# Two-layer block with pooling, windowed, dilated and latent attention

A Trainium2 kernel in Tile, and a series of changes to it. Each change is traced through the code, then its result is given.

The kernel runs two residual layers over 1024 tokens: the first mixes pooled and windowed-attention branches, the second dilated and latent attention. In the projections each fp32 operand is split into a high and a low `F32R` part, so that TensorE takes three matmuls per product; ScalarE and VectorE empty PSUM and make the split parts. At build time `Flow` steps generator lanes by priority, a lower number first, and by estimated event times, and that sets the order of the code. Rings such as `R.W`, `R.pp`, `R.P` and `R.T` count buffers for this ordering only. Tile adds the real waits, and gives slots per tag ("c", "P", "ph", "pl", "H", "t") in the order of first writes.

## The inputs

The reference program's inputs, by name, type and shape:

~~~text
x: float32 [1, 1024, 1024]
w_in: float32 [1, 1024, 2304]
pool_w: float32 [1, 4, 128, 128]
pool_scale: float32 [1, 512]
attn_sinks: float32 [1, 8]
w_out: float32 [1, 1024, 1024]
norm_pre: float32 [1, 1024]
norm_post: float32 [1, 1024]
positions_2: int32 [1, 1024]
attn_norm_g_2: float32 [1, 1024]
w_in_2: float32 [1, 1024, 8096]
b_gate_2: float32 [1, 2048]
mla_q_norm_g_2: float32 [1, 256]
mla_kv_norm_g_2: float32 [1, 128]
w_uq_2: float32 [1, 256, 768]
w_ukv_2: float32 [1, 128, 1024]
w_o_mla_2: float32 [1, 512, 1024]
w_o_dil_2: float32 [1, 512, 1024]
w_out_2: float32 [1, 1024, 1024]
final_norm_g_2: float32 [1024]
~~~

## The kernel

This version passes the check below. Parts that the changes do not touch are left out, as marked.

~~~python
from contextlib import ExitStack
import concourse.bass as bass
import concourse.tile as tile
from concourse import mybir
from concourse._compat import with_exitstack
F32 = mybir.dt.float32
F32R = mybir.dt.float32r
I32 = mybir.dt.int32
AF = mybir.ActivationFunctionType
ALU = mybir.AluOpType
PSUM = bass.MemoryType.PSUM
S = 1024
D = 1024
EPS = 1e-6
KT = 8
C_D1 = 0
C_W = 256
C_M2 = 640
C_IC = 768
C_FREQ = 832
C_ID = 833
C_N = 961
BIG = 1e30
# ... lines 24 to 57 left out
):
# ... lines 59 to 61 left out
    pool = lambda name, bufs, **k: ctx.enter_context(tc.tile_pool(name=name, bufs=bufs, **k))
# ... lines 63 to 75 left out
    def share_banks(s, o, t):
        nonlocal psS, psO, psT
        banks.close()
        psS = banks.enter_context(tc.tile_pool(name="psS", bufs=s, space=PSUM))
        psO = banks.enter_context(tc.tile_pool(name="psO", bufs=o, space=PSUM))
        if t:
            psT = banks.enter_context(tc.tile_pool(name="psT", bufs=t, space=PSUM))
    share_banks(2, 2, 2)
    first = ExitStack()
    xp = first.enter_context(tc.tile_pool(name="xp", bufs=1, side="right"))
    x0 = [xp.tile([128, D], F32, name=f"x{t}") for t in range(4)]
    x0 += [cp.tile([128, D], F32, tag="c", name=f"x{t}") for t in range(4, 8)]
    cc = cst.tile([128, C_ID], F32, name="cc")
    nc.sync.dma_start(x0[0], x[0:128, :])
    idt = cst.tile([128, 128], F32, name="idt")
    nc.sync.dma_start(idt, consts[:, C_ID:C_ID + 128])
    ident = idt
    mhalf = cst.tile([128, 4], F32, name="mhalf")
    nc.gpsimd.memset(mhalf, -0.5)
    def C(name="c", dt=F32):
        return cp.tile([128, 1024], dt, tag="c", name=name)
    def sub_lo(eng, lo, src, hi):
        eng.tensor_tensor(out=lo, in0=src, in1=hi.bitcast(F32), op=ALU.subtract)
    def raw_w():
        return wraw_p.tile([128, KT, 128], F32, tag="wraw", name="wraw")
    def split_w(raw, kt=KT, n=128):
        wh = wts.tile([128, KT, 128], F32R, tag="whi", name="whi")[:, :kt, :n]
        wl = wts.tile([128, KT, 128], F32R, tag="wlo", name="wlo")[:, :kt, :n]
# ... lines 104 to 116 left out
    def tokens(half):
        return slice(512 * half, 512 * half + 512)
    def proj_half(w, h, half, kt=KT, ps=None):
        if ps is None:
            ps = pp.tile([128, 512], F32, tag="pp", name="pp")
# ... lines 122 to 128 left out
    def rstd_of(ss, n):
        shape = list(ss.shape)
        ms = sm.tile(shape, F32, tag="ms", name="ms")
        nc.vector.tensor_scalar(out=ms, in0=ss, scalar1=1.0 / n, scalar2=EPS, op0=ALU.mult, op1=ALU.add)
        rs = sm.tile(shape, F32, tag="rs", name="rs")
        nc.gpsimd.tensor_tensor(out=rs, in0=ms, in1=mhalf[:, :shape[1]], op=ALU.pow)
        return rs
    def new_H():
        return (hp.tile([128, KT, S], F32R, tag="H", name="Hh"), hp.tile([128, KT, S], F32R, tag="H", name="Hl"))
    def flat(ap):
        return ap.rearrange("p a b -> p (a b)")
    class Ev:
        def __init__(self, t=None):
            self.t = t
    class Max:
        def __init__(self, *evs):
            self.evs = evs
        @property
        def t(self):
            ts = [e.t for e in self.evs]
            return None if None in ts else max(ts)
    class Of:
        def __init__(self, f):
            self.f = f
        @property
        def t(self):
            return self.f()
    class Ring:
        def __init__(self, n):
            self.q = [Ev(0.0) for _ in range(n)]
        @property
        def t(self):
            return min((e.t for e in self.q if e.t is not None), default=None)
        def free(self):
            return sum(e.t is not None for e in self.q)
        def take(self):
            i = min((e.t, i) for i, e in enumerate(self.q) if e.t is not None)[1]
            self.q[i] = Ev()
            return self.q[i]
    class Flow:
        HOP, SLACK = 0.15, 0.7
        def __init__(self):
            self.now, self.lanes, self.idle = 0.0, [], []
            self.busy = dict(a=[], v=[], g=[])
# ... lines 173 to 187 left out
        def chain(self, *ops, at=None):
            t = self.now + 0.2 if at is None else at
            for e, us in ops:
                t = self.op(e, us, t + self.HOP) if e in self.busy else t + us
            return t
        def load(self, us=4.0):
            return Ev(self.chain(("a", 1.05), ("v", 1.3), at=self.now + us))
        def add(self, gen, prio):
            lane = [prio, gen, ()]
            self.step(lane)
            if lane[2] is not None:
                self.lanes.append(lane)
                self.lanes.sort(key=lambda l: l[0])
            return lane
        def step(self, lane):
            lane[2] = next(lane[1], None)
        def run(self, *until):
            while any(l[2] is not None for l in until):
                best = None
                for lane in self.lanes:
                    ts = [e.t for e in lane[2]]
                    if None in ts:
                        continue
                    at = max(ts, default=0.0)
                    at += self.SLACK if at > 0.0 else 0.0
                    if at <= self.now:
                        best = (self.now, lane)
                        break
                    if best is None or at < best[0]:
                        best = (at, lane)
                if best is None:
                    raise RuntimeError("nothing can go on: " + ", ".join(f"{l[0]} {l[1].__name__} {l[1].gi_frame.f_lineno} {[e.t for e in l[2]]}" for l in self.lanes))
                at, lane = best
                if at > self.now:
                    self.idle.append((self.now, at))
                    self.now = at
                self.step(lane)
                if lane[2] is None:
                    self.lanes.remove(lane)
                self.between()
    F = Flow()
    class R:
        pp, W = Ring(2), Ring(3)
        kept = 0
    class Item:
        def __init__(self, loads, parts):
            self.loads, self.parts = loads, parts
            self.w, self.ready, self.slots = [], [], []
    class Work(list):
        @property
        def t(self):
            return 0.0 if self else None
    stream = Work()
    current = []
    def ahead():
        for it in current + stream:
            while len(it.w) < len(it.loads):
                if R.W.free() <= R.kept:
                    return
                it.slots.append(R.W.take())
                it.w.append(it.loads[len(it.w)]())
                it.ready.append(F.load())
    F.between = ahead
    def stream_lane():
        while True:
            yield (stream,)
            it = stream.pop(0)
            current[:] = [it]
            for i, (n, rhs, evac, need) in enumerate(it.parts):
                yield (R.pp, Of(lambda: it.ready[n].t if n < len(it.ready) else None)) + tuple(need)
                slot = R.pp.take()
                ps = pp.tile([128, 512], F32, tag="pp", name="pp")
                yield from paced(ps, [((it.w[n][0][:, k], it.w[n][1][:, k]), r) for k, r in enumerate(rhs) if r])
                slot.t = evac(ps)
                for m in {p[0] for p in it.parts[:i + 1]} - {p[0] for p in it.parts[i + 1:]}:
                    if it.slots[m].t is None:
                        it.slots[m].t = F.now
            for s in it.slots:
                if s.t is None:
                    s.t = F.now
    pace = [None]
    allowed = Of(lambda: 0.0 if pace[0] is None or pace[0] >= 1 else None)
    def paced(ps, pairs):
        for _ in mm3_lane(ps, pairs):
            yield (allowed,)
            if pace[0] is not None:
                pace[0] -= 1
    def mm3_lane(ps, pairs, cols=512):
        n = len(pairs)
        for i, ((lh, ll), (rh, rl)) in enumerate(pairs):
            if i:
                yield ()
# ... lines 280 to 286 left out
    def at(us):
        return Ev(F.now + us)
    def once(f, *need):
        yield need
        f()
    class Head:
        def __init__(self, smm, v, tiles, keys, mask, begin, dest, ready, vready, init=None, fill=(), after=None, end=None, scale=0.125):
            self.__dict__.update(locals())
            self.P = []
            self.Pev, self.Pfree = [Ev(), Ev()], [None, None]
            self.sdone, self.vdone = Ev(), Ev()
            self.groups, width = [], 513
            self.last, self.until = {}, {}
            for c, qs in enumerate(keys):
                w = 128 * len(qs)
                if width + w > 512:
                    self.groups.append([])
                    width = 0
                self.groups[-1].append(c)
                width += w
                for (i, _) in qs:
                    self.last[i // 4] = (c, i)
                    self.until[i // 4] = len(self.groups) - 1
            self.parts = [None] * len(self.groups)
            self.gev = [Ev() for _ in self.groups]
            self.gslot = [None] * len(self.groups)
    def score_lane(heads):
        for hd in heads:
            yield (hd.ready[0],)
            hd.begin(hd)
            nm = sm.tile([128, 8], F32, tag="nm", name="nm")
            for half in range(2):
                yield (R.P, hd.ready[half])
                hd.Pfree[half] = R.P.take()
                P = P_p.tile([128, 4, 256], F32, tag="P", name="P")
# ... lines 322 to 325 left out
                for j in range(2):
                    yield (R.S,)
                    slot = R.S.take()
                    ps = psS.tile([128, 2, 256], F32, tag="s", name="pss")
# ... lines 330 to 353 left out
    def turn_lane(heads):
        for hd in heads:
            for n, group in enumerate(hd.groups):
                halves = {i // 4 for c in group for (i, _) in hd.keys[c]}
                yield (R.T, R.pt) + tuple(hd.Pev[b] for b in halves)
                slot, hd.gslot[n] = R.T.take(), R.pt.take()
                ps = psT.tile([128, 512], F32, tag="t", name="pst")
                ph = pt_p.tile([128, 512], F32R, tag="ph", name="ph")
                pl = pt_p.tile([128, 512], F32R, tag="pl", name="pl")
                w, hd.parts[n] = 0, []
                for c in group:
                    hd.parts[n].append((c, ph, pl, w))
                    for (i, p0) in hd.keys[c]:
                        nc.tensor.transpose(ps[:, w:w + 128], hd.P[i // 4][:, i % 4, p0:p0 + 128], ident)
                        F.mm(1, 128)
                        w += 128
                for b in range(2):
                    if hd.until[b] == n:
                        hd.Pfree[b].t = F.now
                nc.scalar.copy(ph[:, :w], ps[:, :w])
                sub_lo(nc.vector, pl[:, :w], ps[:, :w], ph[:, :w])
                slot.t = hd.gev[n].t = F.chain(("a", 0.6), ("v", 0.7))
    def value_lane(heads):
        for hd in heads:
            o, slots, opened = [None, None], [None, None], set()
            for n in range(len(hd.groups)):
                yield (hd.gev[n], hd.vready)
                for (c, ph, pl, cols) in hd.parts[n]:
                    runs = []
                    for x, (i, _) in enumerate(hd.keys[c]):
                        if runs and runs[-1][0] // 4 == i // 4 and runs[-1][0] + runs[-1][2] == i:
                            runs[-1][2] += 1
                        else:
                            runs.append([i, x, 1])
                    for (i, x, w) in runs:
                        b = i // 4
                        if o[b] is None:
                            yield (R.O,)
                            slots[b] = R.O.take()
                            o[b] = psO.tile([128, 512], F32, tag="o", name="pso")
                        q0 = 128 * (i % 4)
                        for part in (ph, pl):
                            nc.tensor.matmul(
                                o[b][:, q0:q0 + 128 * w], hd.v(c), part[:, cols + 128 * x:cols + 128 * (x + w)],
                                start=b not in opened, stop=(part is pl and hd.last[b] == (c, i + w - 1)),
                                skip_group_check=True)
                            opened.add(b)
                        F.mm(2, 128 * w)
                    for b in range(2):
                        if hd.last[b][0] == c:
                            t = ot_p.tile([128, 512], F32, tag="ot", name="ot")[0:64]
                            nc.scalar.copy(t, o[b][64:128])
                            hd.dest(hd, b, o[b][0:64], t)
                            slots[b].t = t_end = F.chain(("a", 0.6), ("v", 0.9))
                hd.gslot[n].t = F.now
            hd.vdone.t = t_end
            if hd.end:
                hd.end(hd)
    def V_lane(vt, v, ready, done):
        for a in range(2):
            yield (R.T, ready)
            slot = R.T.take()
            ps = psT.tile([128, 4, 2, 64], F32, tag="t", name="pst")
            for j in range(4):
                t = 4 * a + j
                nc.tensor.transpose(flat(ps[:, j]), vt[:, 128 * t:128 * t + 128], ident)
            F.mm(4, 128)
            hi = v[:, 4 * a:4 * a + 4, :, 0]
            nc.scalar.copy(hi, ps)
            sub_lo(nc.vector, v[:, 4 * a:4 * a + 4, :, 1], ps, hi)
            slot.t = F.chain(("a", 0.6), ("v", 0.7))
        done.t = slot.t
    cs_d = tc.dram_tile([3, 32, S], F32, name="cs_d")
    def rope_tables():
        ts = [pt_p.tile([128, 512], F32, tag=tag, name="rp").rearrange("p (a b) -> p a b", a=2) for tag in ("ph", "pl", "ph", "pl", "ph")]
        free = [t[:, i] for t in ts for i in range(2)]
        pi = free.pop().bitcast(I32)
        for c in range(4):
            nc.sync.dma_start(pi[32 * c:32 * c + 32], positions[0, 256 * c:256 * c + 256].partition_broadcast(32))
        a, a2, p, r, f = (free.pop() for _ in range(5))
        a1 = free.pop()
        V = nc.vector
        V.tensor_copy(out=a, in_=pi)
        V.tensor_scalar(out=a, in0=a, scalar1=cc[:, C_FREQ:C_FREQ + 1], scalar2=None, op0=ALU.mult)
        V.tensor_copy(out=a1.bitcast(F32R), in_=a)
        sub_lo(V, a2, a, a1)
        parts = turn_parts()
        def less_round(dst, src, magic):
            V.tensor_scalar(out=r, in0=src, scalar1=magic, scalar2=magic, op0=ALU.add, op1=ALU.subtract)
            V.tensor_tensor(out=dst, in0=src, in1=r, op=ALU.subtract)
        MAGIC = 1.5 * 2.0 ** 23
        first = True
        for (v, n) in ((a2, 3), (a1, 4), (a2, 2), (a1, 3), (a2, 1), (a1, 2), (a2, 0), (a1, 1), (a1, 0)):
            V.tensor_scalar(out=p, in0=v, scalar1=parts[n], scalar2=None, op0=ALU.mult)
            if n == 0:
                less_round(p, p, MAGIC * 2.0 ** 12)
            if first:
                less_round(f, p, MAGIC)
            else:
                less_round(p, p, MAGIC)
                V.tensor_tensor(out=f, in0=f, in1=p, op=ALU.add)
            first = False
        TWO_PI = 6.283185307179586
        less_round(p, f, MAGIC)
        V.tensor_scalar(out=f, in0=f, scalar1=0.25, scalar2=None, op0=ALU.add)
        less_round(f, f, MAGIC)
        for n, (v, s) in enumerate(((f, TWO_PI), (p, TWO_PI), (p, -TWO_PI))):
            t = free.pop()
            nc.scalar.activation(out=t, in_=v, func=AF.Sin, scale=s)
            for c in range(4):
                nc.sync.dma_start(cs_d[n][:, 256 * c:256 * c + 256], t[32 * c:32 * c + 32])
# ... lines 465 to 471 left out
    def norm_lane(xt, gain, H, t, need, done):
        yield (need,)
        ss = sm.tile([128, 1], F32, tag="ss", name="ss")
        xn = P_p.tile([128, 1024], F32, tag="P", name="xn")
        nc.scalar.activation(out=xn, in_=xt, func=AF.Square, accum_out=ss)
        rs = rstd_of(ss, D)
        nc.vector.scalar_tensor_tensor(out=xn, in0=xt, scalar=rs, in1=gain, op0=ALU.mult, op1=ALU.mult)
        ready = Ev(F.chain(("a", 1.06), ("v", 0.2), ("g", 0.6), ("v", 1.28), at=need.t))
        tok = slice(128 * t, 128 * t + 128)
        for a in range(2):
            yield (ready, R.T)
            slot = R.T.take()
            ps = psT.tile([128, 4, 128], F32, tag="t", name="pst")
            for j in range(4):
                k = 4 * a + j
                nc.tensor.transpose(ps[:, j, :], xn[:, 128 * k:128 * k + 128], ident)
            F.mm(4, 128)
            hi = H[0][:, 4 * a:4 * a + 4, tok]
            nc.scalar.copy(hi, ps)
            sub_lo(nc.vector, H[1][:, 4 * a:4 * a + 4, tok], ps, hi)
            slot.t = F.chain(("a", 0.6), ("v", 0.7))
        done.t = slot.t
# ... lines 494 to 497 left out
    O_U, O_G, O_Q, O_K, O_V, O_AG = 0, 512, 1024, 1536, 1664, 1792
    def w1(o, j):
        return lambda: load_w(w_in[:, o + 128 * j:o + 128 * j + 128])
    npre = bcast(norm_pre[0], D, "npre")
# ... lines 502 to 510 left out
    scl = cst.tile([128, 4], F32, name="scl")
    nc.sync.dma_start(scl, pool_scale[0].rearrange("(g p) -> p g", p=128), allow_slow_non_contiguous=True)
    nc.vector.tensor_scalar(out=scl, in0=scl, scalar1=0.5, scalar2=None, op0=ALU.mult)
    def wake(n):
        ps = psO.tile([128, 4, 128], F32, tag="o", name="wake")
        for j in range(n):
            nc.tensor.matmul(ps[:, j % 4], ident, ident, start=True, stop=True)
    wake(12)
    F.now = 9.0
    h1 = [Ev() for _ in range(8)]
    H1h = [Max(*h1[:4]), Max(*h1[4:])]
    first_lanes = [F.add(norm_lane(x0[t], npre, H1, t, Ev(7.5 + 2.9 * t), h1[t]), 0.1 * t) for t in range(8)]
    def first_wake():
        for t in range(4):
            yield (h1[t],)
            if t < 3:
                wake(4)
    F.add(first_wake(), 0.05)
    a1_pools = ExitStack()
    a1 = a1_pools.enter_context(tc.tile_pool(name="a1", bufs=1))
    a1q = a1_pools.enter_context(tc.tile_pool(name="a1q", bufs=4))
    ks = [a1.tile([128, 2, S], F32R, name=f"ks{i}") for i in range(2)]
    v1 = a1.tile([128, 8, 2, 2, 64], F32R, name="v1")
# ... lines 534 to 537 left out
    vev = Ev()
    aev = [Ev() for _ in range(4)]
    def k_evac(half):
        def f(ps):
# ... lines 542 to 559 left out
    def q_evac(j, half):
        def f(ps):
            if not half:
                qst[j] = [a1q.tile([128, S], F32R, tag="qs", name="qs") for _ in range(2)]
            c = tokens(half)
            for i in range(2):
                r, z = slice(64 * i, 64 * i + 64), slice(64 - 64 * i, 128 - 64 * i)
                nc.scalar.copy(qst[j][i][r, c], ps[r])
                sub_lo(nc.vector, qst[j][i][z, c], ps[r], qst[j][i][r, c])
            qev[j][half].t = t = F.chain(("a", 0.6), ("v", 0.7), ("a", 0.6), ("v", 0.7))
            return t
        return f
    def kept(n):
        def f():
            return split_w(raws[n])
        return f
    def part(n, half, evac, *need, H=None, evs=None):
        return (n, rhs_of(H or H1, half), evac, ((evs or H1h)[half],) + need)
    stream.append(Item([kept(0), kept(1), w1(O_Q, 0)],
                       [part(n, half, e) for half in range(2)
                        for n, e in enumerate((k_evac(half), v_evac(half), q_evac(0, half)))]))
    sink = cst.tile([128, 8], F32, name="sink")
    nc.sync.dma_start(sink, attn_sinks[0].partition_broadcast(128))
    sink8 = cst.tile([128, 8], F32, name="sink8")
    bm = a1.tile([128, 8, 256], F32, name="bm")
# ... lines 585 to 594 left out
    def make_head(h):
# ... lines 596 to 599 left out
        def begin(hd):
            hd.m = sm.tile([128, 8], F32, tag="m", name="m")
            hd.den = sm.tile([128, 8], F32, tag="den", name="den")
        def normalise(hd, P, nm, half, t):
            h4 = slice(4 * half, 4 * half + 4)
            es = sm.tile([128, 4], F32, tag="es", name="es")
# ... lines 606 to 608 left out
            rd = sm.tile([128, 4], F32, tag="rd", name="rd")
# ... lines 610 to 615 left out
        def dest(hd, b, top, bottom):
            if mixed1[j] is None:
                mixed1[j] = a1m.tile([128, S], F32, tag="mixed", name="mixed")
            nc.vector.tensor_tensor(out=mixed1[j][64 * i:64 * i + 64, tokens(b)], in0=top, in1=bottom, op=ALU.add)
        def end(hd):
            if i:
                F.add(once(lambda: gated(j), aev[j]), 3)
# ... lines 623 to 631 left out
    def ag_evac(j, half):
        def f(ps):
            if not half:
                gate1[j] = a1m.tile([128, S], F32, tag="ag", name="ag")
            t = silu2_half(gate1[j], ps, half)
            if half:
                aev[j].t = t
            return t
        return f
    pool_u, pool_ev = {}, [Ev() for _ in range(4)]
    def u_evac(g, half):
        def f(ps):
            if not half:
                pool_u[g] = C("u")
            nc.scalar.copy(pool_u[g][:, tokens(half)], ps)
            t = F.chain(("a", 0.6))
            if half:
                pool_a(g)
            return t
        return f
    def pool_a(g):
# ... lines 653 to 655 left out
        n = 0
        while step < win:
            d = ws[n % 2]
            (nc.vector if g >= 2 else nc.gpsimd).tensor_tensor(out=d[:, step:], in0=s[:, step:], in1=s[:, :S - step], op=ALU.add)
# ... lines 660 to 663 left out
        e = sm.tile([128, 16], F32, tag="e", name="e")
# ... lines 665 to 667 left out
        spare = lambda n: P_p.tile([128, S], F32R, tag="P", name=n)
        ph = spare("poolh") if g > 1 else C("poolh", F32R)
        pl = spare("pooll") if g > 1 else C("pooll", F32R)
        nc.scalar.copy(ph, s)
        sub_lo(nc.vector, pl, s, ph)
        pool_u[g] = (ph, pl)
        pool_ev[g].t = F.chain(*[("v" if g >= 2 else "g", 1.6)] * (g + 1), ("v", 1.3), ("a", 1.05), ("v", 1.25))
    pool_w2, map_ev = {}, [Ev() for _ in range(4)]
    def load_pool_w(gs):
        n = len(gs)
        raw = ot_p.tile([128, 512], F32, tag="ot", name="pwr")[:, :128 * n]
        nc.sync.dma_start(raw.rearrange("p (g n) -> p g n", n=128), pool_w[0, gs[0]:gs[0] + n].rearrange("g p n -> p g n"))
        wh = pt_p.tile([128, 512], F32R, tag="ph", name="pwh")[:, :128 * n]
        wl = pt_p.tile([128, 512], F32R, tag="pl", name="pwl")[:, :128 * n]
        nc.scalar.copy(wh, raw)
        sub_lo(nc.vector, wl, raw, wh)
        t = F.chain(("a", 0.6), ("v", 0.7), at=F.now + 3.0)
        for i, g in enumerate(gs):
            pool_w2[g] = [p[:, 128 * i:128 * i + 128] for p in (wh, wl)]
            map_ev[g].t = t
    def map0():
        raw = raw_w()[:, :1]
        nc.sync.dma_start(raw[:, 0], pool_w[0, 0])
        w = split_w(raw, 1)
        pool_w2[0] = [t[:, 0] for t in w]
        map_ev[0].t = F.now + 6.0
        return w
    pg = {}
    def pg_evac(g, half):
        def f(ps):
            if not half:
                pg[g] = C("pg")
            t = silu2_half(pg[g], ps, half)
            F.add(map_lane(g, half, Ev(t)), 6)
            mixev[half].append(Ev())
            mix_slot[g, half] = mixev[half][-1]
            return t
        return f
    mix_slot = {}
    def map_lane(g, half, ready):
        yield (ready, pool_ev[g], map_ev[g], R.S)
        slot = R.S.take()
        c = tokens(half)
        ps = psS.tile([128, 512], F32, tag="s", name="pss")
        ph, pl = pool_u[g]
        mm3(ps, [(pool_w2[g], (ph[:, c], pl[:, c]))])
        F.mm(3)
        gt = pg[g]
# ... lines 716 to 718 left out
        mix_slot[g, half].t = slot.t + 2.2
    def pair_item(w, evac, H=None, evs=None):
        return Item([w], [part(0, half, evac(half), H=H, evs=evs) for half in range(2)])
    heads1 = [make_head(h) for h in range(8)]
    def q_item(j):
        need = [hd.sdone for hd in heads1[2 * j - 4:2 * j - 2]] if j > 1 else []
        return Item([w1(O_Q, j)], [part(0, half, q_evac(j, half), *need) for half in range(2)])
    def ag_item(j):
        return pair_item(w1(O_AG, j), lambda half: ag_evac(j, half))
    def u_item(g, *need):
        return Item([w1(O_U, g)], [part(0, half, u_evac(g, half), *need) for half in range(2)])
    done1 = heads1[7].vdone
    stream += [q_item(1), ag_item(0), q_item(2), ag_item(1), u_item(0), q_item(3), ag_item(2),
               Item([w1(O_G, 0), map0], [part(0, half, pg_evac(0, half)) for half in range(2)]),
               u_item(1), u_item(3, done1), u_item(2, done1), ag_item(3),
               Item([w1(O_G, g) for g in (1, 2, 3)],
                    [part(n, half, pg_evac(1 + n, half), *pool_ev[1:]) for half in range(2) for n in range(3)])]
    F.add(stream_lane(), 50)
    F.run(*first_lanes)
    first.close()
    a1m = a1_pools.enter_context(tc.tile_pool(name="a1m", bufs=2))
    lanes = [F.add(score_lane(heads1), 8), F.add(turn_lane(heads1), 6), F.add(value_lane(heads1), 5)]
    F.add(once(lambda: load_pool_w([1, 2, 3]), heads1[7].vdone), 3)
    F.run(*lanes)
    F.run(*[l for l in F.lanes if l[0] == 3])
    a1_pools.close()
    H2 = new_H()
    y_pools = ExitStack()
    wo_p = y_pools.enter_context(tc.tile_pool(name="wo", bufs=1))
    wo = [wo_p.tile([128, KT, D], F32R, name=f"wo{i}") for i in range(2)]
    def load_cols(dst, src, n):
# ... lines 750 to 753 left out
        sub_lo(nc.vector, dst[1][:, :, c], raw, dst[0][:, :, c])
        return F.load()
    woev = [Ev() for _ in range(8)]
    def wo_lane():
# ... lines 758 to 764 left out
    H2h = [Max(*h2[:4]), Max(*h2[4:])]
    def token_loads(src, ready, dst):
        for t in range(8):
            yield (ready(t), R.W)
            slot = R.W.take()
            dst.append((load_w(src[:, 128 * t:128 * t + 128]), slot, F.load(5.0)))
    class Nth:
        def __init__(self, l, n):
            self.l, self.n = l, n
        @property
        def t(self):
            return self.l[self.n][2].t if len(self.l) > self.n else None
    def mix_ready(t):
        def f():
            m = mixev[t // 4]
            return Max(*m).t if len(m) == 8 else None
        return Of(f)
    def pair_banks(t):
        ring, p, tag = ((R.S, psS, "s"), (R.O, psO, "o"))[t % 2]
        return Of(lambda: Max(*ring.q).t), ring, p, tag
    mixw = []
    def y_lane(t):
        free, ring, p, tag = pair_banks(t)
        yield (Nth(mixw, t), free) + tuple(woev)
        if t == 1:
            rope_tables()
        if t == 7:
            late_items()
        mx, wslot, _ = mixw[t]
        xt = C("xt")
        nc.sync.dma_start(xt, x[128 * t:128 * t + 128, :])
        slots = [ring.take(), ring.take()]
        ys = [p.tile([128, 512], F32, tag=tag, name="y") for _ in range(2)]
        ss = sm.tile([128, 2], F32, tag="ss2", name="ss2")
        y = C("y")
        for n in range(2):
            c = tokens(n)
            yield from mm3_lane(ys[n], [((mx[0][:, k], mx[1][:, k]), (wo[0][:, k, c], wo[1][:, k, c])) for k in range(KT)])
            nc.scalar.activation(out=y[:, c], in_=ys[n], func=AF.Square, accum_out=ss[:, n:n + 1])
        wslot.t = F.now
        nc.vector.tensor_tensor(out=ss[:, 0:1], in0=ss[:, 0:1], in1=ss[:, 1:2], op=ALU.add)
        rs = rstd_of(ss[:, 0:1], D)
        for n in range(2):
            c = tokens(n)
            nc.vector.scalar_tensor_tensor(out=y[:, c], in0=ys[n], scalar=rs, in1=npost[:, c], op0=ALU.mult, op1=ALU.mult)
        slots[0].t = slots[1].t = F.chain(("a", 0.6), ("v", 0.3), ("g", 0.6), ("v", 0.75), ("v", 0.75))
        nc.vector.tensor_tensor(out=y, in0=y, in1=xt, op=ALU.add)
        nc.sync.dma_start(out[128 * t:128 * t + 128, :] if stop == "x1" else x1_d[128 * t:128 * t + 128, :], y)
        last = F.add(norm_lane(y, ang, H2, t, Ev(F.chain(("v", 1.2), at=slots[0].t)), h2[t]), 1)
        if t < 6:
            yield from y_lane(t + 1)
        elif t == 6:
            y_end.append(F.add(y_lane(7), 5))
        else:
            y_end.append(last)
    y_end = []
    F.add(token_loads(mix_d, mix_ready, mixw), 2)
    O_C, O_Z, O_QD, O_KD, O_VD, O_ZD, O_GM, O_GD = 0, 416, 928, 2464, 4000, 5536, 6048, 7072
# ... lines 823 to 834 left out
    def w2(o, j):
        return lambda: load_w(W2[:, o + 128 * j:o + 128 * j + 128])
    bgate = cst.tile([128, 16], F32, name="bgate")
    nc.sync.dma_start(bgate, b_gate[0].rearrange("(j p) -> p j", p=128), allow_slow_non_contiguous=True)
    nc.vector.tensor_scalar(out=bgate, in0=bgate, scalar1=0.5, scalar2=None, op0=ALU.mult)
    def to_rows(dst, j, evac):
        box, done = [], Ev()
        def f(half):
# ... lines 843 to 858 left out
    def gate_item(j):
        f, done = to_rows(g_d, j, gate_half(j))
        gate_ev.append(done)
        return pair_item(w2(O_GM, j), f, H2, H2h)
    def z_item(o, dst, j, evs):
        f, done = to_rows(dst, j, silu2_half)
        evs.append(done)
        return pair_item(w2(o, j), f, H2, H2h)
    RES = (1, 4, 16)
    def perm(ap, g):
# ... lines 869 to 873 left out
    def late_items():
        stream.append(Item([w2(O_ZD, j) for j in range(2)],
                           [part(j, half, zz[j][0](half), H=H2, evs=H2h) for half in range(2) for j in range(2)]))
    F.run(F.add(y_lane(0), 55))
    F.run(*y_end)
    F.run(*y_end)
    y_pools.close()
    if stop == "x1":
# ... lines 882 to 889 left out
    dt1 = sc.enter_context(tc.tile_pool(name="dilt", bufs=1))
    dq = sc.enter_context(tc.tile_pool(name="dilq", bufs=3))
    dp = sc.enter_context(tc.tile_pool(name="dil", bufs=2))
    cosT = dt1.tile([128, S], F32, name="cosT")
    sinT = dt1.tile([128, S], F32, name="sinT")
# ... lines 895 to 912 left out
    class Unit:
        def __init__(self, j, g):
            self.j, self.g = j, g
            self.kev, self.qev, self.vev = Ev(), Ev(), Ev()
            self.og = None
            self.heads = [self.head(i) for i in range(2)]
        def head(self, i):
# ... lines 920 to 924 left out
            def begin(hd):
                if self.j not in sts:
                    sts[self.j] = dp.tile([128, 2, 3, 2, 8], F32, tag="st", name="st")
                hd.m, hd.den = sts[self.j][:, 0, self.g, i], sts[self.j][:, 1, self.g, i]
            def dest(hd, b, top, bottom):
                if self.og is None:
                    self.og = dp.tile([128, S], F32, tag="og", name="og", bufs=1)
                if self.g == 0:
                    o = self.og[r, tokens(b)]
                else:
                    n = RES[self.g] // 2
                    o = perm(self.og[r], self.g)[:, n * b:n * b + n]
                    top, bottom = (v.rearrange("p (r l) -> p r l", r=n) for v in (top, bottom))
                nc.vector.tensor_tensor(out=o, in0=top, in1=bottom, op=ALU.add)
            def end(hd):
                if i:
                    nc.sync.dma_start(og_d[self.j, self.g], self.og)
                    if self.g == 2:
                        F.add(st_lane(self.j, hd.vdone), 11)
# ... lines 944 to 962 left out
        def q_evac(self):
            box = []
            def f(half):
                def g(ps):
                    e = self.roped(box, ps, half)
                    if half:
                        a = box[0]
                        self.qs = [dq.tile([128, S], F32R, tag="qs", name="qs") for i in range(2)]
                        for i in range(2):
                            r, z = slice(64 * i, 64 * i + 64), slice(64 - 64 * i, 128 - 64 * i)
                            nc.scalar.copy(grouped(self.qs[i][r], self.g), perm(a[r], self.g))
                            sub_lo(nc.vector, grouped(self.qs[i][z], self.g), perm(a[r], self.g), grouped(self.qs[i][r], self.g))
                        self.qev.t = F.chain(("a", 1.7), ("v", 2.0), ("v", 2.0), at=box[1])
                    return e
                return g
            return f
        def k_evac(self):
            box = []
            def f(half):
                def g(ps):
                    e = self.roped(box, ps, half)
                    if half:
                        a = box[0]
                        hi, lo = C("kh", F32R), C("kl", F32R)
                        self.kh = [dq.tile([128, S], F32R, tag="kh", name="khd") for i in range(2)]
                        self.kl = [dq.tile([128, S], F32R, tag="kl", name="kld") for i in range(2)]
# ... lines 989 to 998 left out
        def v_evac(self):
            box = []
            def f(half):
                def h(ps):
# ... lines 1003 to 1014 left out
                    if half:
                        self.v = dp.tile([128, 8, 2, 2, 64], F32R, tag="v", name="v")
# ... lines 1017 to 1030 left out
    def st_lane(j, ready):
# ... lines 1032 to 1034 left out
        ps = psT.tile([128, 128], F32, tag="t", name="pst")
        nc.tensor.transpose(ps[0:96], st.rearrange("p a g h i -> p (a g h i)"), ident)
        F.mm(1, 128)
        sT = ot_p.tile([128, 512], F32, tag="ot", name="sT")[0:96, 0:128]
# ... lines 1039 to 1042 left out
    def merge_lane(j, slot):
# ... lines 1044 to 1057 left out
        M = cx[0:16, 768:896]
# ... lines 1059 to 1104 left out
    qtab, ktab, krT, gc = (P_p.tile([128, 1024], F32, tag="P", name=n) for n in ("qtab", "ktab", "krT", "gc"))
# ... lines 1106 to 1111 left out
    def ps_s():
        return psS.tile([128, 512], F32, tag="s", name="pss")
    MSC = 96 ** -0.5
# ... lines 1115 to 1118 left out
    ct_p = s2.enter_context(tc.tile_pool(name="ct", bufs=1))
    cT = [ct_p.tile([128, 3, S], F32R, name=f"cT{i}") for i in range(2)]
    s3 = ExitStack()
    wc_p = s3.enter_context(tc.tile_pool(name="wc", bufs=1, side="right"))
    wc = [wc_p.tile([128, KT, 416], F32R, name=f"wc{i}") for i in range(2)]
# ... lines 1124 to 1133 left out
    def c_lane():
        yield (at(11.0),)
        for t in range(8):
# ... lines 1137 to 1141 left out
            cn = ot_p.tile([128, 512], F32, tag="ot", name="cn")
            ss = sm.tile([128, 2], F32, tag="ss2", name="ss2")
# ... lines 1144 to 1154 left out
    def ct_lane(t, cn, ready):
# ... lines 1156 to 1158 left out
        pt = psS.tile([128, 4, 128], F32, tag="s", name="pst")
# ... lines 1160 to 1171 left out
    wq_p = s3.enter_context(tc.tile_pool(name="wq", bufs=1, side="right"))
    wq = [wq_p.tile([128, 2, 8, 128], F32R, name=f"wq{i}") for i in range(2)]
# ... lines 1174 to 1190 left out
    def uq_lane():
        yield (at(9.0),)
        for h in range(8):
            q = C("q")
            for half in range(2):
# ... lines 1196 to 1200 left out
                r = ot_p.tile([128, 512], F32, tag="ot", name="qr")
# ... lines 1202 to 1209 left out
    vm_p = sc.enter_context(tc.tile_pool(name="vm", bufs=1, side="right"))
    vm = vm_p.tile([128, 8, 8, 129], F32R, name="vm")
# ... lines 1212 to 1247 left out
    qk_p = sc.enter_context(tc.tile_pool(name="qk", bufs=2))
    ones = cst.tile([128, 1], F32R, name="ones")
# ... lines 1250 to 1255 left out
    def load_qk(h):
        res = []
        for nm in "qk":
# ... lines 1259 to 1265 left out
            hi = qk_p.tile([128, S], F32R, tag=nm + "h", name=nm + "h")
            lo = qk_p.tile([128, S], F32R, tag=nm + "l", name=nm + "l")
# ... lines 1268 to 1270 left out
        mx = sm.tile([128, 2, 8], F32, tag="mx", name="mx")
# ... lines 1272 to 1274 left out
    def max_lane():
        for h in range(8):
            yield (loaded[h],)
            q, k, mx = qks[h]
            for i in range(8):
                for n in range(2):
                    yield (R.S, R.mx)
                    slot, mslot = R.S.take(), R.mx.take()
                    ps = psS.tile([128, 512], F32, tag="s", name="pst")
# ... lines 1284 to 1290 left out
            ps = psS.tile([128, 128], F32, tag="s", name="pst")[0:8]
            nc.tensor.transpose(ps, mx[:, 0], ident)
            F.mm(1, 128)
            t = ot_p.tile([128, 2, 256], F32R, tag="ot", name="mt")[0:8, :, 0:128]
# ... lines 1295 to 1300 left out
    def key_sums(e, h, half, ready):
        yield (ready, R.P)
        Pslot = R.P.take()
        ehl = P_p.tile([128, 2, 512], F32R, tag="P", name="ehl")
# ... lines 1305 to 1309 left out
        ps = psS.tile([128, 512], F32, tag="s", name="psd")[0:1]
# ... lines 1311 to 1314 left out
        d = ot_p.tile([128, 512], F32, tag="ot", name="den")[0:1]
# ... lines 1316 to 1319 left out
    def finish(j):
# ... lines 1321 to 1323 left out
        rd2 = sm.tile([128, 2, 16], F32, tag="rd2", name="rd2", bufs=2)
# ... lines 1325 to 1335 left out
        nc.sync.dma_start(ag_d[row], a)
        ag_ev[j].t = F.chain(("g", 2.7), ("g", 2.7), at=F.now + 8.0) + 2.5
    ag_ev = [Ev() for _ in range(4)]
    MLA_FIRST, MLA_TILES = 3, 8
    R.pl, R.mx = Ring(4), Ring(2)
    def exp_lane():
        for h in range(8):
# ... lines 1343 to 1346 left out
            for half in range(2):
                c = tokens(half)
                acc = None
                for kb in range(8):
                    key = slice(128 * kb, 128 * kb + 128)
                    yield (R.S, R.pl) + ((R.P,) if kb % 2 == 0 else ())
                    slot, pslot = R.S.take(), R.pl.take()
                    if kb % 2 == 0:
                        Eslot = R.P.take()
                        E = P_p.tile([128, 2, 512], F32R, tag="P", name="E")
                    ps = ps_s()
# ... lines 1358 to 1363 left out
                    pl = pt_p.tile([128, 512], F32R, tag="ph" if kb % 4 == 3 else "pl", name="pl")
# ... lines 1365 to 1370 left out
                    if kb == 1:
                        acc = pt_p.tile([128, 512], F32, tag="ph", name="acc")
# ... lines 1373 to 1378 left out
    def product_lane():
        for h in range(8):
            for half in range(2):
# ... lines 1382 to 1384 left out
                o = psO.tile([128, 512], F32, tag="o", name="pso")
                o2 = psO.tile([128, 512], F32, tag="o", name="pso2")
                for kb in range(8):
# ... lines 1388 to 1393 left out
                    if kb % 2:
                        Eslot.t = F.now
                t = ot_p.tile([128, 512], F32, tag="ot", name="ot")
                u = ot_p.tile([128, 512], F32, tag="ot", name="ou")
# ... lines 1398 to 1405 left out
            if h % 2:
                F.add(once(lambda j=h // 2: finish(j), *den_ev[h - 1], *den_ev[h], *out_ev[h], z_ev[h // 2]), 20)
    pace[0] = 14 * MLA_FIRST
    load_qk(0)
    lanes = [F.add(product_lane(), 5), F.add(exp_lane(), 8), F.add(max_lane(), 7)]
    F.run(*lanes)
    pace[0] = None
    sc.close()
    dr = ctx.enter_context(tc.tile_pool(name="dr", bufs=1))
    def rhs(name):
        return [dr.tile([128, 4, S], F32R, name=f"{name}{i}") for i in range(2)]
    def split_rhs(t, k, raw):
        nc.scalar.copy(t[0][:, k], raw)
        sub_lo(nc.vector, t[1][:, k], raw, t[0][:, k])
        return Ev(F.chain(("a", 1.05), ("v", 1.3), at=F.now + 3.0))
    mg_ev = [[], []]
    def gates(g, j):
# ... lines 1423 to 1433 left out
    def dil_w(j):
        def f():
            gd[j] = gates(P_p.tile([128, S], F32, tag="P", name="gd"), 8 + j)
            return load_w(cols(w_o_dil, j), kt=4)
        return f
# ... lines 1439 to 1447 left out
    def both_w(j):
        def f():
# ... lines 1450 to 1452 left out
            gd[j] = gates(P_p.tile([128, S], F32, tag="P", name="gd"), 8 + j)
# ... lines 1454 to 1473 left out
    for k in range(4):
        raw = P_p.tile([128, S], F32, tag="P", name="raw")
# ... lines 1476 to 1485 left out
    EARLY = 4
# ... lines 1487 to 1501 left out
    def out_lane():
        for t in range(8):
            free, ring, p, tag = pair_banks(t)
            yield (Nth(mgw, t), free) + tuple(wo2_ev)
            mx, wslot, _ = mgw[t]
            x1 = C("x1")
            nc.sync.dma_start(x1, x1_d[128 * t:128 * t + 128, :])
            ss = sm.tile([128, 2], F32, tag="ss2", name="ss2")
            y = C("y")
            for n in range(2):
                c = tokens(n)
                slot = ring.take()
                ps = p.tile([128, 512], F32, tag=tag, name="y")
                yield from mm3_lane(ps, [((mx[0][:, k], mx[1][:, k]), (wo2[0][:, k, c], wo2[1][:, k, c])) for k in range(KT)])
                nc.vector.scalar_tensor_tensor(out=x1[:, c], in0=ps, scalar=0.25, in1=x1[:, c], op0=ALU.mult, op1=ALU.add)
                nc.scalar.activation(out=y[:, c], in_=x1[:, c], func=AF.Square, accum_out=ss[:, n:n + 1])
                slot.t = F.chain(("v", 0.7))
            wslot.t = F.now
            nc.vector.tensor_tensor(out=ss[:, 0:1], in0=ss[:, 0:1], in1=ss[:, 1:2], op=ALU.add)
            rs = rstd_of(ss[:, 0:1], D)
            for n in range(2):
                c = tokens(n)
                nc.vector.scalar_tensor_tensor(out=y[:, c], in0=x1[:, c], scalar=rs, in1=fin[:, c], op0=ALU.mult, op1=ALU.mult)
                nc.sync.dma_start(out[128 * t:128 * t + 128, c], y[:, c])
    F.run(F.add(out_lane(), 60))
_INS = ['x', 'w_in', 'pool_w', 'pool_scale', 'attn_sinks', 'w_out', 'norm_pre', 'norm_post', 'positions_2',
        'attn_norm_g_2', 'w_in_2', 'b_gate_2', 'mla_q_norm_g_2', 'mla_kv_norm_g_2', 'w_uq_2', 'w_ukv_2',
        'w_o_mla_2', 'w_o_dil_2', 'w_out_2', 'final_norm_g_2']
_OUTS = [((1, 1024, 1024), 'float32')]
def kernel(**inputs):
# ... lines 1532 to 1538 left out
    for name in _INS:
        a = _np.ascontiguousarray(inputs[name])
        arrays[f"in_{name}_dram"] = a
        args.append(nc.dram_tensor(f"in_{name}_dram", a.shape, _mybir.dt.from_np(a.dtype), kind="ExternalInput").ap())
    a = constants()
    arrays["in_consts_dram"] = a
    args.append(nc.dram_tensor("in_consts_dram", a.shape, _mybir.dt.from_np(a.dtype), kind="ExternalInput").ap())
    for i, (shape, dtype) in enumerate(_OUTS):
        dt = _mybir.dt.from_np(_np.dtype(dtype))
        args.append(nc.dram_tensor(f"out_{i}_dram", shape, dt, kind="ExternalOutput").ap())
# ... lines 1549 to 1554 left out
~~~

## The check

Each version is built for the chip and then run in the instruction-level simulator with its race detector on. The run must end, and the outputs must be finite and agree with the reference within bounds. A version can fail by a data race (a PSUM bank conflict among them), a semaphore race, a deadlock, NaN or inf, wrong values, a read of memory that it has not written, or a refusal by the build. The simulator fills memory that was never written with NaN and refuses most reads of bytes that still belong to an earlier tile. Tile gives a tile its slot at its first write; tiles of one tag take their slots in the order in which the code first writes them, while other ready work may be reordered; a deadlock over slots is found when the kernel is built.

## Change 1, to the kernel above

~~~diff
--- before.py
+++ after.py
@@ -404,9 +404,8 @@
                             t = ot_p.tile([128, 512], F32, tag="ot", name="ot")[0:64]
                             nc.scalar.copy(t, o[b][64:128])
                             hd.dest(hd, b, o[b][0:64], t)
-                            slots[b].t = t_end = F.chain(("a", 0.6), ("v", 0.9))
+                            slots[b].t = hd.vdone.t = F.chain(("a", 0.6), ("v", 0.9))
                 hd.gslot[n].t = F.now
-            hd.vdone.t = t_end
             if hd.end:
                 hd.end(hd)
     def V_lane(vt, v, ready, done):
@@ -425,8 +424,8 @@
         done.t = slot.t
     cs_d = tc.dram_tile([3, 32, S], F32, name="cs_d")
     def rope_tables():
-        ts = [pt_p.tile([128, 512], F32, tag=tag, name="rp").rearrange("p (a b) -> p a b", a=2) for tag in ("ph", "pl", "ph", "pl", "ph")]
-        free = [t[:, i] for t in ts for i in range(2)]
+        ts = [C("rp").rearrange("p (a b) -> p a b", a=4) for _ in range(3)]
+        free = [t[:, i] for t in ts for i in range(4)]
         pi = free.pop().bitcast(I32)
         for c in range(4):
             nc.sync.dma_start(pi[32 * c:32 * c + 32], positions[0, 256 * c:256 * c + 256].partition_broadcast(32))
@@ -737,6 +736,7 @@
     F.run(*first_lanes)
     first.close()
     a1m = a1_pools.enter_context(tc.tile_pool(name="a1m", bufs=2))
+    F.add(once(rope_tables, aev[0]), 40)
     lanes = [F.add(score_lane(heads1), 8), F.add(turn_lane(heads1), 6), F.add(value_lane(heads1), 5)]
     F.add(once(lambda: load_pool_w([1, 2, 3]), heads1[7].vdone), 3)
     F.run(*lanes)
@@ -786,8 +786,6 @@
     def y_lane(t):
         free, ring, p, tag = pair_banks(t)
         yield (Nth(mixw, t), free) + tuple(woev)
-        if t == 1:
-            rope_tables()
         if t == 7:
             late_items()
         mx, wslot, _ = mixw[t]
~~~

The change runs `rope_tables` on three `C("rp")` tiles in a lane opened by `aev[0]`, and sets `hd.vdone.t` at each `dest` of `value_lane`. Two things are to be checked: whether the three "c" slots come free through work that does not itself wait on `rope_tables`, and whether `load_pool_w` and the items needing `done1` claim their slots only after head 7's remaining uses.

`rope_tables` now takes three `C("rp")` tiles; "c" has at least five slots, since the item of the last three `O_G` loads holds three "pg" tiles beside group 1's `poolh` and `pooll`. Its lane has priority 40 and `stream_lane` 50, so once `aev[0].t` plus 0.7 has passed the stream takes no step before it. Four parts, `q_item(2)` and `ag_item(1)`, still lie ahead of `u_item(0)`. The earlier `x0` and "vt" tiles are read by `norm_lane` and `V_lane`, and the "rp" tiles are freed by their own vector, `AF.Sin` and DMA work. Neither side waits for the other.

`hd.vdone.t` is now set at the first `dest`, with half 1 still to come. `load_pool_w` takes one "ph" and one "pl" outside `R.pt`. The code before the diff held `a1` and `a2` on two "pl" tiles together, and `exp_lane` keeps `acc` on "ph" while `kb` 3 takes another, so a pair remains, and each group's pair is freed by its own value matmuls. `pool_a(3)` claims "P" only after 48 matmuls at priority 50. By then `score_lane`, at 8, has claimed its tile. Every claim can be served.

Verdict: it passes the check.

Result: the version passed the check.

## Change 2, on top of change 1

This one passes the check and is taken as given; later changes start from it.

~~~diff
--- before.py
+++ after.py
@@ -527,7 +527,7 @@
     F.add(first_wake(), 0.05)
     a1_pools = ExitStack()
     a1 = a1_pools.enter_context(tc.tile_pool(name="a1", bufs=1))
-    a1q = a1_pools.enter_context(tc.tile_pool(name="a1q", bufs=4))
+    a1q = a1_pools.enter_context(tc.tile_pool(name="a1q", bufs=3))
     ks = [a1.tile([128, 2, S], F32R, name=f"ks{i}") for i in range(2)]
     v1 = a1.tile([128, 8, 2, 2, 64], F32R, name="v1")
     vt1 = C("vt")
@@ -671,7 +671,7 @@
         sub_lo(nc.vector, pl, s, ph)
         pool_u[g] = (ph, pl)
         pool_ev[g].t = F.chain(*[("v" if g >= 2 else "g", 1.6)] * (g + 1), ("v", 1.3), ("a", 1.05), ("v", 1.25))
-    pool_w2, map_ev = {}, [Ev() for _ in range(4)]
+    pool_w2 = {}
     def load_pool_w(gs):
         n = len(gs)
         raw = ot_p.tile([128, 512], F32, tag="ot", name="pwr")[:, :128 * n]
@@ -680,16 +680,14 @@
         wl = pt_p.tile([128, 512], F32R, tag="pl", name="pwl")[:, :128 * n]
         nc.scalar.copy(wh, raw)
         sub_lo(nc.vector, wl, raw, wh)
-        t = F.chain(("a", 0.6), ("v", 0.7), at=F.now + 3.0)
+        R.pt.take().t = F.now
         for i, g in enumerate(gs):
-            pool_w2[g] = [p[:, 128 * i:128 * i + 128] for p in (wh, wl)]
-            map_ev[g].t = t
+            pool_w2[g] = [t[:, 128 * i:128 * i + 128] for t in (wh, wl)]
     def map0():
         raw = raw_w()[:, :1]
         nc.sync.dma_start(raw[:, 0], pool_w[0, 0])
         w = split_w(raw, 1)
         pool_w2[0] = [t[:, 0] for t in w]
-        map_ev[0].t = F.now + 6.0
         return w
     pg = {}
     def pg_evac(g, half):
@@ -704,7 +702,7 @@
         return f
     mix_slot = {}
     def map_lane(g, half, ready):
-        yield (ready, pool_ev[g], map_ev[g], R.S)
+        yield (ready, pool_ev[g], R.S)
         slot = R.S.take()
         c = tokens(half)
         ps = psS.tile([128, 512], F32, tag="s", name="pss")
@@ -718,27 +716,23 @@
         mix_slot[g, half].t = slot.t + 2.2
     def pair_item(w, evac, H=None, evs=None):
         return Item([w], [part(0, half, evac(half), H=H, evs=evs) for half in range(2)])
+    for j in range(4):
+        if j:
+            stream.append(pair_item(w1(O_Q, j), lambda half, j=j: q_evac(j, half)))
+        stream.append(pair_item(w1(O_AG, j), lambda half, j=j: ag_evac(j, half)))
+        if j in (0, 2):
+            stream.append(pair_item(w1(O_U, j // 2), lambda half, j=j: u_evac(j // 2, half)))
+        if j == 1:
+            stream.append(Item([w1(O_G, 0), map0], [part(0, half, pg_evac(0, half)) for half in range(2)]))
     heads1 = [make_head(h) for h in range(8)]
-    def q_item(j):
-        need = [hd.sdone for hd in heads1[2 * j - 4:2 * j - 2]] if j > 1 else []
-        return Item([w1(O_Q, j)], [part(0, half, q_evac(j, half), *need) for half in range(2)])
-    def ag_item(j):
-        return pair_item(w1(O_AG, j), lambda half: ag_evac(j, half))
-    def u_item(g, *need):
-        return Item([w1(O_U, g)], [part(0, half, u_evac(g, half), *need) for half in range(2)])
-    done1 = heads1[7].vdone
-    stream += [q_item(1), ag_item(0), q_item(2), ag_item(1), u_item(0), q_item(3), ag_item(2),
-               Item([w1(O_G, 0), map0], [part(0, half, pg_evac(0, half)) for half in range(2)]),
-               u_item(1), u_item(3, done1), u_item(2, done1), ag_item(3),
-               Item([w1(O_G, g) for g in (1, 2, 3)],
-                    [part(n, half, pg_evac(1 + n, half), *pool_ev[1:]) for half in range(2) for n in range(3)])]
     F.add(stream_lane(), 50)
     F.run(*first_lanes)
     first.close()
     a1m = a1_pools.enter_context(tc.tile_pool(name="a1m", bufs=2))
     F.add(once(rope_tables, aev[0]), 40)
     lanes = [F.add(score_lane(heads1), 8), F.add(turn_lane(heads1), 6), F.add(value_lane(heads1), 5)]
-    F.add(once(lambda: load_pool_w([1, 2, 3]), heads1[7].vdone), 3)
+    for g in (3, 2):
+        stream.append(pair_item(w1(O_U, g), lambda half, g=g: u_evac(g, half)))
     F.run(*lanes)
     F.run(*[l for l in F.lanes if l[0] == 3])
     a1_pools.close()
@@ -753,6 +747,9 @@
         nc.scalar.copy(dst[0][:, :, c], raw)
         sub_lo(nc.vector, dst[1][:, :, c], raw, dst[0][:, :, c])
         return F.load()
+    load_pool_w([1, 2, 3])
+    stream.append(Item([w1(O_G, g) for g in (1, 2, 3)],
+                       [part(n, half, pg_evac(1 + n, half)) for half in range(2) for n in range(3)]))
     woev = [Ev() for _ in range(8)]
     def wo_lane():
         for n in range(8):
~~~

## Change 3, on top of change 2

~~~diff
--- before.py
+++ after.py
@@ -404,8 +404,9 @@
                             t = ot_p.tile([128, 512], F32, tag="ot", name="ot")[0:64]
                             nc.scalar.copy(t, o[b][64:128])
                             hd.dest(hd, b, o[b][0:64], t)
-                            slots[b].t = hd.vdone.t = F.chain(("a", 0.6), ("v", 0.9))
+                            slots[b].t = t_end = F.chain(("a", 0.6), ("v", 0.9))
                 hd.gslot[n].t = F.now
+            hd.vdone.t = t_end
             if hd.end:
                 hd.end(hd)
     def V_lane(vt, v, ready, done):
@@ -424,8 +425,8 @@
         done.t = slot.t
     cs_d = tc.dram_tile([3, 32, S], F32, name="cs_d")
     def rope_tables():
-        ts = [C("rp").rearrange("p (a b) -> p a b", a=4) for _ in range(3)]
-        free = [t[:, i] for t in ts for i in range(4)]
+        ts = [pt_p.tile([128, 512], F32, tag=tag, name="rp").rearrange("p (a b) -> p a b", a=2) for tag in ("ph", "pl", "ph", "pl", "ph")]
+        free = [t[:, i] for t in ts for i in range(2)]
         pi = free.pop().bitcast(I32)
         for c in range(4):
             nc.sync.dma_start(pi[32 * c:32 * c + 32], positions[0, 256 * c:256 * c + 256].partition_broadcast(32))
@@ -806,10 +807,8 @@
         nc.vector.tensor_tensor(out=y, in0=y, in1=xt, op=ALU.add)
         nc.sync.dma_start(out[128 * t:128 * t + 128, :] if stop == "x1" else x1_d[128 * t:128 * t + 128, :], y)
         last = F.add(norm_lane(y, ang, H2, t, Ev(F.chain(("v", 1.2), at=slots[0].t)), h2[t]), 1)
-        if t < 6:
+        if t < 7:
             yield from y_lane(t + 1)
-        elif t == 6:
-            y_end.append(F.add(y_lane(7), 5))
         else:
             y_end.append(last)
     y_end = []
@@ -869,8 +868,8 @@
     def late_items():
         stream.append(Item([w2(O_ZD, j) for j in range(2)],
                            [part(j, half, zz[j][0](half), H=H2, evs=H2h) for half in range(2) for j in range(2)]))
-    F.run(F.add(y_lane(0), 55))
-    F.run(*y_end)
+    yl = F.add(y_lane(0), 5)
+    F.run(yl)
     F.run(*y_end)
     y_pools.close()
     if stop == "x1":
@@ -1518,7 +1517,7 @@
                 c = tokens(n)
                 nc.vector.scalar_tensor_tensor(out=y[:, c], in0=x1[:, c], scalar=rs, in1=fin[:, c], op0=ALU.mult, op1=ALU.mult)
                 nc.sync.dma_start(out[128 * t:128 * t + 128, c], y[:, c])
-    F.run(F.add(out_lane(), 60))
+    F.run(F.add(out_lane(), 20))
 _INS = ['x', 'w_in', 'pool_w', 'pool_scale', 'attn_sinks', 'w_out', 'norm_pre', 'norm_post', 'positions_2',
         'attn_norm_g_2', 'w_in_2', 'b_gate_2', 'mla_q_norm_g_2', 'mla_kv_norm_g_2', 'w_uq_2', 'w_ukv_2',
         'w_o_mla_2', 'w_o_dil_2', 'w_out_2', 'final_norm_g_2']
~~~

The change returns `rope_tables` to five `pt_p` tiles in its `aev[0]` lane, sets `vdone` after the last group, merges `y_lane(7)`, and raises the `y_lane` and `out_lane` priorities. Two things are to be checked: whether "c" slots for `xt` and `y` come free without waiting on later `map_lane` work, and whether "ph" and "pl" slots suffice for `rope_tables` beside the groups `R.pt` admits.

`xt` is last read by the add into `y`, and `y` by its store and its `norm_lane`. The "pg" tiles are first written in half 0, ahead of `xt`, so they claim nothing behind it. `rope_tables` takes three "ph" and two "pl" tiles, as the unchanged kernel did; its own vector, `AF.Sin` and DMA work frees them, and value matmuls free each group's pair. Neither place closes a circle.

Tag "H" does. The `O_G` item returns its first `R.W` slot after part four of six. `token_loads`, at 2, takes it, and 8.35 µs later `y_lane(0)`, at 5, outranks `stream_lane`, at 50. The two parts left are 48 matmuls of 512 columns, 10.4 µs at 216 ns, and they read `H1`.

`norm_lane` for tile 0 fills the two "t" slots, and its `nc.scalar.copy(hi, ps)` must open `H2`. Pool `hp` has two "H" slots, both held by `H1`, so it waits for `H1`. Tile 1's transposes wait for a "t" slot, and the `H1` matmuls stand behind them: a deadlock.

Verdict: it deadlocks.

Result: the version deadlocked.

~~~text
DeadlockException: Deadlock detected!
Tile Hh_2465 (needed by I-2898, InstTensorCopy from kernel.py::490) is waiting for a slot of tag 'H' of pool 'hp' (bufs=2); all of that tag's slots are held by Hh_120, Hl_121.
Tile pst_2986 (needed by I-2987, InstMatmult from kernel.py::487) is waiting for a slot of tag 't' of pool 'psT' (bufs=2); all of that tag's slots are held by pst_2893, pst_2900.
If the tiles on a line above must be live at the same time, raise bufs= for their tag or give some of them another tag.
  line 1543, in kernel: with _tile.TileContext(nc, schedule_with_timeline_sim=True) as tc:
~~~

## Change 4, on top of change 2

~~~diff
--- before.py
+++ after.py
@@ -527,7 +527,7 @@
     F.add(first_wake(), 0.05)
     a1_pools = ExitStack()
     a1 = a1_pools.enter_context(tc.tile_pool(name="a1", bufs=1))
-    a1q = a1_pools.enter_context(tc.tile_pool(name="a1q", bufs=3))
+    a1q = a1_pools.enter_context(tc.tile_pool(name="a1q", bufs=4))
     ks = [a1.tile([128, 2, S], F32R, name=f"ks{i}") for i in range(2)]
     v1 = a1.tile([128, 8, 2, 2, 64], F32R, name="v1")
     vt1 = C("vt")
@@ -671,7 +671,7 @@
         sub_lo(nc.vector, pl, s, ph)
         pool_u[g] = (ph, pl)
         pool_ev[g].t = F.chain(*[("v" if g >= 2 else "g", 1.6)] * (g + 1), ("v", 1.3), ("a", 1.05), ("v", 1.25))
-    pool_w2 = {}
+    pool_w2, map_ev = {}, [Ev() for _ in range(4)]
     def load_pool_w(gs):
         n = len(gs)
         raw = ot_p.tile([128, 512], F32, tag="ot", name="pwr")[:, :128 * n]
@@ -806,10 +806,8 @@
         nc.vector.tensor_tensor(out=y, in0=y, in1=xt, op=ALU.add)
         nc.sync.dma_start(out[128 * t:128 * t + 128, :] if stop == "x1" else x1_d[128 * t:128 * t + 128, :], y)
         last = F.add(norm_lane(y, ang, H2, t, Ev(F.chain(("v", 1.2), at=slots[0].t)), h2[t]), 1)
-        if t < 6:
+        if t < 7:
             yield from y_lane(t + 1)
-        elif t == 6:
-            y_end.append(F.add(y_lane(7), 5))
         else:
             y_end.append(last)
     y_end = []
@@ -869,8 +867,8 @@
     def late_items():
         stream.append(Item([w2(O_ZD, j) for j in range(2)],
                            [part(j, half, zz[j][0](half), H=H2, evs=H2h) for half in range(2) for j in range(2)]))
-    F.run(F.add(y_lane(0), 55))
-    F.run(*y_end)
+    yl = F.add(y_lane(0), 5)
+    F.run(yl)
     F.run(*y_end)
     y_pools.close()
     if stop == "x1":
@@ -1518,7 +1516,7 @@
                 c = tokens(n)
                 nc.vector.scalar_tensor_tensor(out=y[:, c], in0=x1[:, c], scalar=rs, in1=fin[:, c], op0=ALU.mult, op1=ALU.mult)
                 nc.sync.dma_start(out[128 * t:128 * t + 128, c], y[:, c])
-    F.run(F.add(out_lane(), 60))
+    F.run(F.add(out_lane(), 20))
 _INS = ['x', 'w_in', 'pool_w', 'pool_scale', 'attn_sinks', 'w_out', 'norm_pre', 'norm_post', 'positions_2',
         'attn_norm_g_2', 'w_in_2', 'b_gate_2', 'mla_q_norm_g_2', 'mla_kv_norm_g_2', 'w_uq_2', 'w_ukv_2',
         'w_o_mla_2', 'w_o_dil_2', 'w_out_2', 'final_norm_g_2']
~~~

The change restores four `a1q` buffers, creates an unused `map_ev`, keeps `y_lane(7)` in one lane at priority 5, and runs `out_lane` at priority 20. Two things are to be checked: whether `y_lane`, ranked above `map_lane` and `stream_lane`, gets its "c" slots and banks without blocking their remaining work, and whether `out_lane`'s `x1`, `y` and ring slots are free while `stream_lane` items remain.

`xt` goes with its add, and `y` with its store and `norm_lane`. What rank 5 displaces is `stream_lane`, at 50. The `O_G` item holds all of `Ring(3)` with `half` outermost, so its first slot returns after part four of six. `token_loads`, at 2, takes it; `mix_ready(0)` needs half 0 only. The load opens after 5.0 + 2.65 + 0.7 = 8.35 µs. The two parts left are 48 matmuls on `H1`, 10.4 µs at the 216 ns that the Trainium skill ("TensorE: Matmul & The Clock Gate") gives for 512 columns. `y_lane(0)` and its successors go before the rest.

`norm_lane` for tile 0 fills both "t" slots, and `nc.scalar.copy(hi, ps)` opens `H2`. An "H" tile is 32 KiB. Two pairs and `wo` would make 192 KiB, but pool `hp` has two "H" slots, both held by `H1`, so `H2` waits for `H1`. Tile 1's transposes wait for a "t" slot, which waits for that copy; the `H1` matmuls stand behind those transposes. The circle is closed.

The fourth `a1q` buffer and `map_ev` change nothing here, and `out_lane` comes only after this deadlock.

Verdict: it deadlocks.

Result: the version deadlocked.

~~~text
DeadlockException: Deadlock detected!
Tile Hh_2463 (needed by I-2896, InstTensorCopy from kernel.py::489) is waiting for a slot of tag 'H' of pool 'hp' (bufs=2); all of that tag's slots are held by Hh_120, Hl_121.
Tile pst_2984 (needed by I-2985, InstMatmult from kernel.py::486) is waiting for a slot of tag 't' of pool 'psT' (bufs=2); all of that tag's slots are held by pst_2891, pst_2898.
If the tiles on a line above must be live at the same time, raise bufs= for their tag or give some of them another tag.
  line 1542, in kernel: with _tile.TileContext(nc, schedule_with_timeline_sim=True) as tc:
~~~
